# A change to a kernel

A Trainium2 kernel in raw Bass. Each change is traced through the code before it is run; then its result is given, and at the end why.

## The inputs

From the reference program:

~~~python
D_MODEL = 1024
BATCH = 1
SEQ = 256
DEPTH = 2
CTX_LEN = 256
GRID_W = 64
HEAD_DIM = 64
N_HEADS = 8
N_KV_HEADS = 2
GQA = N_HEADS // N_KV_HEADS
ATTN_WIDTH = N_HEADS * HEAD_DIM
KV_WIDTH = N_KV_HEADS * HEAD_DIM
WINDOW = 128
ATTN_BLOCK = 128
ATTN_SCALE = HEAD_DIM ** -0.5
ROPE_BASE = 10000.0
CONV_WIDTH = D_MODEL // 4
GM_WIDTH = D_MODEL // 4
GM_GROUPS = 4
GM_HEAD = GM_WIDTH // GM_GROUPS
CHUNK = 128
MIX_WIDTH = ATTN_WIDTH + CONV_WIDTH + GM_WIDTH
IN_WIDTH = ATTN_WIDTH + 2 * KV_WIDTH + 3 * CONV_WIDTH + 2 * GM_WIDTH
SPLIT_POINTS = (ATTN_WIDTH,
                ATTN_WIDTH + KV_WIDTH,
                ATTN_WIDTH + 2 * KV_WIDTH,
                ATTN_WIDTH + 2 * KV_WIDTH + CONV_WIDTH,
                ATTN_WIDTH + 2 * KV_WIDTH + 2 * CONV_WIDTH,
                ATTN_WIDTH + 2 * KV_WIDTH + 3 * CONV_WIDTH,
                ATTN_WIDTH + 2 * KV_WIDTH + 3 * CONV_WIDTH + GM_WIDTH)
N_GROUPS = 4
EXP_PER_GROUP = 8
TOP_K = 2
MOE_BLOCK = 128
def setup_inputs(seed=0):
    out = dict(first_inputs(seed))
    for name, value in second_inputs(seed + 1).items():
        if name != "x":
            out[name + "_2"] = value
    return out
def setup_inputs(seed=0):
    import zlib
    import numpy as np
    out = dict(_drawn_inputs(seed))
    spreads = {}
    factors = {'attn_sink': 8.0,
     'gm_bs': 5.396,
     'b_rg': 6.98,
     'b_re': 3.906,
     'swa_sinks_2': 8.0,
     'ssm_norm_w_2': 3.565,
     'norm_xq_w_2': 8.0,
     'norm_mem_w_2': 8.0}
    for name, (base, spread) in spreads.items():
        noise = np.random.default_rng([zlib.crc32(name.encode()), seed]).standard_normal(out[name].shape)
        drawn = base * np.exp(spread * noise) if base else spread * noise
        out[name] = __import__('jax').numpy.asarray(drawn.astype(out[name].dtype))
    for name, factor in factors.items():
        out[name] = (out[name] * factor).astype(out[name].dtype)
    return out
~~~

## The kernel

This version passes the check below. Parts that the changes do not touch are left out, as marked.

~~~python
from collections import defaultdict
from contextlib import ExitStack
import numpy as np
import concourse.bass as bass
from concourse import mybir
F32 = mybir.dt.float32
I32 = mybir.dt.int32
ALU = mybir.AluOpType
ACT = mybir.ActivationFunctionType
AX = mybir.AxisListType.X
P = 128
D = 1024
DC = D // P
DEPTH = 2
NX = 2
NH, HD, NKV = 8, 64, 2
GQA = NH // NKV
E = 32
NG, EPG = 4, 8
ALPHA = (2 * DEPTH) ** 0.25
EPS = 1e-6
QSCALE = HD ** -0.5
MEM_QSCALE = 256 ** -0.5
RING = 4
TILE = DC * 512
UNROLL = 4
OVERFLOW = tuple((2 * n - 1) // (P + 1) for n in (4 * P, 2 * P))
SLOT_BLOCKS = (8, 4)
XS_W = SLOT_BLOCKS[0] * P + P
ADA_TILES, IN_TILES, OUT_TILES, KV_TILES = 12, 4, 2, 4
IN2_TILES, OUT2_TILES, MEM_TILES = 12, 4, 5
STREAM = ("x0", "qb", "kb", "vb", "x1", "x2", "z0", "z1", "ga", "gb")
TURNED = ("x0", "x1", "x2", "qb", "kb")
_C = {}
_o = 0
for _n, _w in (("ident", 128), ("ustrict", 128), ("z0", 128), ("uincl", 128), ("ones", 128),
               ("z1", 128), ("causal", 128), ("none", 128), ("ge", 128), ("z2", 128),
               ("gt", 128), ("causal2", 128), ("iota", 128), ("tokid", 4), ("ropeA", 256),
               ("ropeB", 256)):
    _C[_n] = _o
    _o += _w
CONST_W = _o
def constants():
# ... lines 44 to 47 left out
    def put(name, v):
        v = np.asarray(v, np.float32)
        c[:, _C[name]:_C[name] + v.shape[1]] = v
    put("ident", i == j)
    put("ustrict", i < j)
    put("uincl", i <= j)
# ... lines 54 to 61 left out
    for t in range(NX):
# ... lines 63 to 65 left out
        col = (pos % 64).astype(np.float32)[:, None] * fr
        cos = np.concatenate([np.cos(row)] * 2 + [np.cos(col)] * 2, 1)
        sin = np.concatenate([-np.sin(row), np.sin(row), -np.sin(col), np.sin(col)], 1)
        o = _C["ropeA"] + t * 128
        c[:, o:o + 64], c[:, o + 64:o + 128] = cos, sin
        inv = np.float32(1.0) / (np.float32(10000.0) ** (np.arange(0, 64, 2, dtype=np.float32) / np.float32(64)))
        ang = pos.astype(np.float32)[:, None] * inv
        o = _C["ropeB"] + t * 128
        c[:, o:o + 64] = np.concatenate([np.cos(ang)] * 2, 1)
        c[:, o + 64:o + 128] = np.concatenate([-np.sin(ang), np.sin(ang)], 1)
    return c
def build(nc, d):
    with ExitStack() as ctx:
        program(nc, d, ctx)
def program(nc, d, ctx):
    def sb(name, shape, dt=F32):
        return ctx.enter_context(nc.sbuf_tensor(name, shape, dt))
    def sem(name):
        return ctx.enter_context(nc.semaphore(name))
    cst = sb("cst", [P, CONST_W])
    ring = sb("ring", [P, RING, DC, 512])
    S = sb("S", [P, 4, D])
    hb = sb("hb", [P, 4, D])
    hT = sb("hT", [P, 4 * D])
    modB = sb("modB", [P, 4, D])
# ... lines 91 to 100 left out
    SCR = 14900
    scr = sb("scr", [P, SCR])
    ps = ctx.enter_context(nc.psum_tensor("ps", [P, 8, 512], F32))
    def const(name, w=P, off=0):
        return cst[:, _C[name] + off:_C[name] + off + w]
    ident = const("ident")
    iota = const("iota")
    class Carve:
        def __init__(self, start=0):
            self.at = start
        def __call__(self, *shape):
            n = int(np.prod(shape))
            v = scr[:, self.at:self.at + n]
            self.at += n
            assert self.at <= SCR, self.at
            if len(shape) == 2:
                v = v.rearrange("p (a b) -> p a b", a=shape[0])
            if len(shape) == 3:
                v = v.rearrange("p (a b c) -> p a b c", a=shape[0], b=shape[1])
            return v
# ... lines 121 to 166 left out
    R = [cv(4, 128), cv(4, 128)]
    ov3 = cv(8, 32)
    ov4 = cv(8, 32)
    assert cv.at <= 4096, cv.at
    cv = Carve(4096)
    memT = cv(DC, 256)
# ... lines 173 to 182 left out
    kbT = cv(4, 256)
    xsn = scr[:, cv.at - 2048:cv.at].rearrange("p (a b) -> p a b", a=2)
    xp = cv(12, 259)
    xc = cv(12, 256)
# ... lines 187 to 192 left out
    W = sbuf_s
    W2 = sbuf_p
    cbm = sbuf_pT.rearrange("p a b c -> p (a b c)")[:, 0:512].rearrange("p (t g l) -> p t g l", t=2, g=2)
    stT = qaT.rearrange("p a b -> p (a b)").rearrange("p (g x) -> p g x", g=2)
    zB = modB[:, 0:2, :]
    gaB = modB[:, 2, :].rearrange("p (t x) -> p t x", t=2)
    gbB = modB[:, 3, :].rearrange("p (t x) -> p t x", t=2)
    mixB = hb[:, :, :].rearrange("p a b -> p (a b)").rearrange("p (t x) -> p t x", t=2)
    hB = S[:, 2:4, :]
    ydec = hB[:, 0, 0:512]
    class Cols:
        def __init__(self):
            self.at = 0
        def __call__(self, n):
            v = small[:, self.at:self.at + n]
            self.at += n
            assert self.at <= 1024
            return v
    col = Cols()
# ... lines 212 to 231 left out
    eacs = col(16)
    dst = col(16)
    cwB = col(48).rearrange("p (c k) -> p c k", c=12)
    cbB = col(12)
    ce = col(16).rearrange("p (c x) -> p c x", c=8)
    ov1 = col(8)
    nmem = col(16).rearrange("p (l c) -> p l c", l=2)
    mod_d = nc.dram_tensor("mod_scratch", (DEPTH, 2, 6 * D), F32, kind="Internal").ap()
    memT_d = nc.dram_tensor("memT_scratch", (DEPTH, P, 2048), F32, kind="Internal").ap()
    kv_d = nc.dram_tensor("kv_scratch", (DEPTH, P, TILE), F32, kind="Internal").ap()
    tok_d = nc.dram_tensor("tok_scratch", (512, D), F32, kind="Internal").ap()
    ys_d = nc.dram_tensor("ys_scratch", ((E + OVERFLOW[0]) * P, D), F32, kind="Internal").ap()
    ring_full = [sem(f"ring_full{i}") for i in range(RING)]
    acc_full, acc_free = sem("acc_full"), sem("acc_free")
    av_full, av_free = sem("av_full"), sem("av_free")
    mem_rows, mem_norm, mem_out, mem_in = sem("mem_rows"), sem("mem_norm"), sem("mem_out"), sem("mem_in")
    kv_out = sem("kv_out")
    norm_in, norm_used = sem("norm_in"), sem("norm_used")
    tp_full, tp_free = sem("tp_full"), sem("tp_free")
# ... lines 251 to 255 left out
    rows_out = sem("rows_out")
    mod_in = sem("mod_in")
# ... lines 258 to 289 left out
    def acc(n):
        return ps[:, n % 3, :]
    av_bank_ = ps[:, 3, :]
    def tpb(n):
        return ps[:, 4 + n % 2, :]
    def scb(n):
        return ps[:, 6 + n % 2, :]
    SEG_A = ADA_TILES + IN_TILES + OUT_TILES + KV_TILES
    SEG_B = IN2_TILES + OUT2_TILES + MEM_TILES
    baseA, baseM, baseB = [], [], []
# ... lines 300 to 316 left out
    def par_a(l, k):
        return 16 * (10 * l + k)
    def par_b(l):
        return 16 * (20 + 8 * (l + 1))
    def norm_b(l, k):
        return 16 * (2 * l + k + 1)
    def memory_tile(g):
        flat = ring[:, g % RING, :, :].rearrange("p c n -> p (c n)")
        return (flat[:, 0:2048].rearrange("p (c t) -> p c t", c=8),
                flat[:, 2048:4096].rearrange("p (t n) -> p t n", t=2))
    block = ctx.enter_context(nc.Block())
    @block.tensor
    def _(pe):
        T = defaultdict(int)
        mm = nc.tensor.matmul
        def acc_bank():
            if T["acc"] >= 3:
                pe.wait_ge(acc_free, T["acc"] - 2)
            T["acc"] += 1
            return acc(T["acc"] - 1)
        def av_bank():
            if T["av"] >= 1:
                pe.wait_ge(av_free, T["av"])
            T["av"] += 1
            return av_bank_
        def tp_bank():
            if T["tp"] >= 2:
                pe.wait_ge(tp_free, T["tp"] - 1)
            T["tp"] += 1
            return tpb(T["tp"] - 1)
        def sc_bank():
            if T["sc"] >= 2:
                pe.wait_ge(sc_free, T["sc"] - 1)
            T["sc"] += 1
            return scb(T["sc"] - 1)
        def tile(g):
            pe.wait_ge(ring_full[g % RING], 16 * (g // RING + 1))
            return ring[:, g % RING, :, :]
        def release(g):
            released[g] = (acc_full, T["acc"])
        def need(name, s, n=1):
            T[name] += n
            pe.wait_ge(s, T[name])
        def turn(chunks):
            bank = tp_bank()
            for i, c in enumerate(chunks):
                last = nc.tensor.transpose(bank[:, i * P:(i + 1) * P], c, ident)
            last.then_inc(tp_full, 1)
        def turn_rows(t, src, n):
            for c in range(0, n, 4):
                turn([src[:, (c + i) * P:(c + i + 1) * P] for i in range(min(4, n - c))])
        def rows_times(lhs, w, cols, n=DC):
            bank = acc_bank()
            for c in range(n):
                last = mm(bank[:, 0:cols], lhs(c), w(c), start=(c == 0), stop=(c == n - 1))
            last.then_inc(acc_full, 1)
        def attention(units, score, values, nkc, hw, fill=None, fills=0):
# ... lines 374 to 377 left out
            for i, (n, h) in enumerate(units):
# ... lines 379 to 382 left out
                if i < fills:
                    fill()
                pe.wait_ge(tp_free, T["tp"])
                if h % per == 0:
                    bank = av_bank()
# ... lines 388 to 393 left out
        def gqa_score(qT, kT, lo, hi):
            def score(n, h):
                bank = sc_bank()
                o = HD * (h % 2)
                mm(bank[:, 0:hi(n) - lo(n)], qT[o:o + HD, h // 2, n * P:(n + 1) * P],
                   kT[o:o + HD, h // GQA, lo(n):hi(n)], start=True, stop=True).then_inc(sc_full, 1)
            return score
        pe.wait_ge(const_in, 16 * 3)
        for l in range(DEPTH):
            g = baseA[l]
            nt = 4 if l < DEPTH - 1 else NX
            if l == 0:
                pe.wait_ge(c_ready, 1)
            for j in range(ADA_TILES):
                w = tile(g)
                bank = acc_bank()
                for c in range(DC):
                    for q in range(4):
                        last = mm(bank[32 * q:32 * q + 32, 0:P], cact32[:, c, :], w[:, c, q * P:(q + 1) * P],
                                  start=(c == 0), stop=(c == DC - 1))
                last.then_inc(acc_full, 1)
                release(g)
                g += 1
                if l == 0 and j == 5:
                    pe.wait_ge(mem_norm, 1)
                    for t in range(NX):
                        turn_rows(t, hb[:, t, :], DC)
            for t in range(4):
                need("h", h_ready)
                turn_rows(t, hb[:, t, :], DC)
            pe.wait_ge(tp_free, T["tp"])
            w = tile(g)
            for t in range(nt):
                rows_times(lambda c: hT8[:, c, t * P:(t + 1) * P], lambda c: w[:, c, :], 512)
            release(g)
# ... lines 429 to 448 left out
            for t in range(4):
# ... lines 450 to 452 left out
                turn([hb[:, t, 512 + i * P:512 + (i + 1) * P] for i in range(2)])
            pe.wait_ge(tp_free, T["tp"])
            need("v", v_ready)
            for t in range(nt):
# ... lines 457 to 468 left out
            for t in range(nt):
                need("h", h_ready)
                turn([hb[:, t, i * P:(i + 1) * P] for i in range(4)])
                turn([hb[:, t, (6 + i) * P:(7 + i) * P] for i in range(2)])
            pe.wait_ge(tp_free, T["tp"])
            need("v", v_ready)
            for j in range(OUT_TILES):
# ... lines 476 to 482 left out
            def memory_keys(k):
                w = tile(g + k // 2)
                bank = sc_bank()
                for q in range(2):
                    m = 2 * (k % 2) + q
                    for c in range(DC):
                        last = mm(bank[:, q * 256:(q + 1) * 256], w[:, c, m * P:(m + 1) * P], memT[:, c, :],
                                  start=(c == 0), stop=(c == DC - 1))
                last.then_inc(sc_full, 1)
                released[g + k // 2] = (sc_full, T["sc"])
            def memory_values(k):
                w = tile(g + 2 + k // 2)
                bank = sc_bank()
                t = k % 2
                for c in range(DC):
                    last = mm(bank, memT[:, c, t * P:(t + 1) * P], w[:, c, :], start=(c == 0), stop=(c == DC - 1))
                last.then_inc(sc_full, 1)
                released[g + 2 + k // 2] = (sc_full, T["sc"])
            for k in range(4):
                memory_keys(k)
            for t in range(nt):
                need("h", h_ready)
                turn_rows(t, hb[:, t, :], DC)
            pe.wait_ge(tp_free, T["tp"])
            pe.wait_ge(par_in, par_a(l, 10))
            for t in range(nt):
# ... lines 509 to 531 left out
            pe.wait_ge(av_free, T["av"])
            pe.wait_ge(tp_free, T["tp"])
            pe.wait_ge(sc_free, T["sc"])
            K0 = slot_blocks_before[l]
# ... lines 536 to 564 left out
            with pe.Fori(0, E // UNROLL) as i:
                for u in range(UNROLL):
                    p = u % 2
                    def moe_tile(k):
                        q = G0 + 3 * u + k
                        pe.wait_ge(ring_full[q % RING], i * 48 + 16 * (q // RING + 1))
                        return ring[:, q % RING, :, :]
                    b = i * UNROLL + (B0 + u)
                    pe.wait_ge(m_xc, i * UNROLL + (B0 + l + u + 1))
                    w = (moe_tile(0), moe_tile(1))
                    is_wide = pe.value_load(wide[0:1, bass.ds(i * UNROLL + u, 1)], min_val=0, max_val=1)
                    def up(flag):
                        for k, (bank, done) in enumerate(((p, m_h1), (2 + p, m_h3))):
                            products(bank, lambda c: w[k][:, c, :], DC, 512, lambda c: xgT[:, p, c, :],
                                     flag).then_inc(done, 1)
# ... lines 580 to 631 left out
        for l in range(DEPTH):
            g = baseB[l]
            for t in range(NX):
                need("h", h_ready)
                for c in (0, 4):
                    turn([hB[:, t, (c + i) * P:(c + i + 1) * P] for i in range(4)])
            pe.wait_ge(tp_free, T["tp"])
            def rows(g, t, cols, half=None):
                w = tile(g)
                if half in (None, 0):
                    T["open"] = acc_bank()
                for c in range(DC) if half is None else range(4 * half, 4 * half + 4):
                    last = mm(T["open"][:, 0:cols], hT16[:, c, t * P:(t + 1) * P], w[:, c, 0:cols],
                              start=(c == 0), stop=(c == DC - 1))
                if half in (None, 1):
                    last.then_inc(acc_full, 1)
                    release(g)
            def cols_T(g, part, half=None):
                w = tile(g)
                if half in (None, 0):
                    T["open"] = acc_bank()
                for q in range(2) if half is None else (half,):
                    m = 2 * part + q
                    for c in range(DC):
                        last = mm(T["open"][:, q * 256:(q + 1) * 256], w[:, c, m * P:(m + 1) * P], hT16[:, c, :],
                                  start=(c == 0), stop=(c == DC - 1))
                if half in (None, 1):
                    last.then_inc(acc_full, 1)
                    release(g)
            stream_at = g + 2
            def stream(k, half=None):
                (cols_T if STREAM[k // 2] in TURNED else lambda g, t, half: rows(g, t, 512, half))(
                    stream_at + k // 2, k % 2, half)
            def fill():
                stream(T["half"] // 2, T["half"] % 2)
                T["half"] += 1
# ... lines 668 to 673 left out
            for t in range(NX):
                need("qk", qk_ready)
                turn([mixB[:, t, i * P:(i + 1) * P] for i in range(4)])
                turn([mixB[:, t, 512 + i * P:512 + (i + 1) * P] for i in range(2)])
            pe.wait_ge(tp_free, T["tp"])
            attention([(n, h) for n in range(NX) for h in range(NH)],
                      gqa_score(qaT, kaT, lambda n: 0, lambda n: 256),
# ... lines 681 to 690 left out
            def fox_score(n, h):
                bank = sc_bank()
                o = HD * (h % 2)
                mm(bank[:, 0:256], qbT[o:o + HD, h // 2, n * P:(n + 1) * P], kbT[o:o + HD, h // 2, :],
                   start=True, stop=False)
                mm(bank[:, 0:256], spf[:, 0, h:h + 1].to_broadcast([P, P]), const("uincl", 256),
                   start=False, stop=False)
                mm(bank[:, 0:256], spf[:, 1, h:h + 1].to_broadcast([P, P]), const("z0", 256),
                   start=False, stop=True).then_inc(sc_full, 1)
# ... lines 700 to 715 left out
            need("v", v_ready)
            pe.wait_ge(tp_free, T["tp"])
            for q in range(2):
                bank = acc_bank()
                mm(bank, bmn[:, q * P:(q + 1) * P], xds[:, q * 512:(q + 1) * 512],
                   start=True, stop=True).then_inc(acc_full, 1)
            def decay(i):
                t, q4 = i // 4, i % 4
                bank = sc_bank()
                for q in range(4):
                    h = 4 * q4 + q
                    last = mm(bank[:, q * P:(q + 1) * P], dta[:, t, h:h + 1].to_broadcast([P, P]),
                              const("uincl"), start=True, stop=True)
                last.then_inc(sc_full, 1)
# ... lines 730 to 753 left out
            def mixed(n, t, k, bank):
                w = tile(g + 2 * k + n)
                for c in range(DC):
                    last = mm(bank, hT16[:, 8 * k + c, t * P:(t + 1) * P], w[:, c, :],
                              start=(k == 0 and c == 0), stop=(k == 1 and c == DC - 1))
                return last
            for t in range(NX):
                need("h", h_ready)
                for c in (0, 4):
                    turn([mixB[:, t, (c + i) * P:(c + i + 1) * P] for i in range(4)])
            pe.wait_ge(tp_free, T["tp"])
            banks = {}
            for n, t in ((0, 0), (0, 1), (1, 0)):
                banks[n, t] = acc_bank()
                mixed(n, t, 0, banks[n, t])
            for t in range(NX):
                need("h", h_ready)
                for c in (8, 12):
                    turn([mixB[:, t, (c + i) * P:(c + i + 1) * P] for i in range(4)])
            pe.wait_ge(tp_free, T["tp"])
            for n, t in ((0, 0), (0, 1), (1, 0)):
                mixed(n, t, 1, banks[n, t]).then_inc(acc_full, 1)
# ... lines 776 to 781 left out
            for t in range(NX):
                need("h", h_ready)
                for c in (0, 4):
                    turn([hB[:, t, (c + i) * P:(c + i + 1) * P] for i in range(4)])
            pe.wait_ge(tp_free, T["tp"])
            for j in range(2):
                for part in range(2):
                    cols_T(g + j, part)
            kmT, vm = memory_tile(g + 2)
            def mem_score(n, h):
                bank = sc_bank()
                for k in range(2):
                    last = mm(bank[:, 0:256], qmT[:, 2 * h + k, n * P:(n + 1) * P], kmT[:, 2 * h + k, :],
                              start=(k == 0), stop=(k == 1))
                last.then_inc(sc_full, 1)
# ... lines 797 to 801 left out
            for t in range(NX):
                need("h", h_ready)
                for c in (0, 4):
                    turn([mixB[:, t, (c + i) * P:(c + i + 1) * P] for i in range(4)])
            pe.wait_ge(tp_free, T["tp"])
            for j in range(2):
                for t in range(NX):
                    rows(g + 3 + j, t, 512)
    @block.sync
    def _(sp_):
        sp_.dma_start(cst[:, :], d["consts"]).then_inc(const_in, 16)
        sp_.dma_start(S[:, 0:2, :], d["x"].rearrange("(t p) n -> p t n", p=P)).then_inc(const_in, 16)
        sp_.dma_start(S[:, 2:4, :], d["ctx"].rearrange("(t p) n -> p t n", p=P)).then_inc(const_in, 16)
        def slot(g):
            if g >= RING:
                s, v = released[g - RING]
                sp_.wait_ge(s, v)
            return ring[:, g % RING, :, :].rearrange("p c n -> p (c n)")
        def dense(src, n, g):
            for i in range(n):
                dst = slot(g + i)
                sp_.dma_start(dst, src[i]).then_inc(ring_full[(g + i) % RING], 16)
        for l in range(DEPTH):
            dense(d["denseA"][l], SEG_A, baseA[l])
            G0, B0 = baseM[l], blocks_before[l]
            dense(d["moe"][l], 3 * UNROLL, G0)
            with sp_.Fori(0, E // UNROLL - 1) as i:
                for j in range(3 * UNROLL):
                    q = j - RING
                    s = (m_h1, m_h3, m_y)[q % 3]
                    sp_.wait_ge(s, i * UNROLL + (B0 + UNROLL + q // 3 + 1))
                    sp_.dma_start(ring[:, (G0 + j) % RING, :, :].rearrange("p c n -> p (c n)"),
                                  d["moe"][l][i * (3 * UNROLL) + (3 * UNROLL + j)]).then_inc(ring_full[(G0 + j) % RING], 16)
            o = ov[l]
            sp_.wait_ge(idx_ready, l + 1)
            n_over = sp_.value_load(ovid[0:1, 8:9], min_val=0, max_val=8)
            with sp_.If(n_over > 0):
                sp_.wait_ge(m_y, B0 + E)
                for j in range(OVERFLOW[l]):
                    if j > 0:
                        sp_.wait_ge(o["y"], j)
                    e = sp_.value_load(ovid[0:1, j:j + 1], min_val=0, max_val=E - 1)
                    for k, n in enumerate(("w1_in", "w3_in", "w2_in")):
                        sp_.dma_start(ring[:, (G0 + 3 * E + k) % RING, :, :].rearrange("p c n -> p (c n)"),
                                      d["moe"][l][e * 3 + k]).then_inc(o[n], 16)
                sp_.wait_ge(o["y"], OVERFLOW[l])
        for l in range(DEPTH):
            kv_at = IN2_TILES + OUT2_TILES + 2
            dense(d["denseB"][l], kv_at, baseB[l])
            at = baseB[l] + kv_at
            dst = slot(at)
            sp_.wait_ge(kv_out, 16 * (l + 1))
            sp_.dma_start(dst, kv_d[l]).then_inc(ring_full[at % RING], 16)
            dense(d["denseB"][l][kv_at:], SEG_B - kv_at - 1, at + 1)
        sp_.wait_ge(out_ready, 1)
        sp_.dma_start(d["out"].rearrange("(t p) n -> p t n", p=P), hb[:, 0:2, :]).then_inc(out_done, 16)
        sp_.wait_ge(out_done, 16)
    @block.gpsimd
    def _(pool):
        T = defaultdict(int)
        def load(dst, src, s):
            pool.dma_start(dst, src).then_inc(s, 16)
        def used(n=1):
            T["used"] += n
            pool.wait_ge(mod_used, T["used"])
        for p in range(2):
            load(idcol[0:1, p:p + 1], d["consts"].bitcast(I32)[0:1, 0:1], m_yw[p])
        load(hb[:, 0:2, :], d["mem_2"].rearrange("(t p) n -> p t n", p=P), mem_rows)
        load(nmem.rearrange("p l c -> p (l c)"), d["norm_mem_cols"], mem_rows)
        for l in range(DEPTH):
            nt = 4 if l < DEPTH - 1 else NX
            if l > 0:
                pool.wait_ge(phase, 2 * (2 * l))
            bada = d["b_ada"][l:l + 1, :].rearrange("a (n j x) -> a j n x", n=ADA_TILES, j=4)
            for j in range(4):
                load(mst[32 * j:32 * j + 32, :, :], bada[:, j, :, :].to_broadcast([32, ADA_TILES, P]), bada_in)
            if l == 0:
                load(cact[:, :, :].rearrange("p a b -> p (a b)"), d["cpack"], bada_in)
# ... lines 880 to 884 left out
            for half in range(2):
                T["rr"] += 1
                pool.wait_ge(rows_ready, T["rr"])
                sl = slice(half * ADA_TILES // 2, (half + 1) * ADA_TILES // 2)
                for r in range(2):
                    load(mod_d[l, r].rearrange("(n j x) -> j n x", n=ADA_TILES, j=4)[:, sl, :],
                         mst[r:P:32, sl, :], rows_out)
                T["ro"] += 32
                pool.wait_ge(rows_out, T["ro"])
                if half == 0:
                    for r in range(2):
                        for k in range(2):
                            load(modB[:, 2 * r + k, :],
                                 mod_d[l, r:r + 1, k * D:(k + 1) * D].to_broadcast([P, D]), mod_in)
            load(gmw.rearrange("p a b -> p (a b)"), d["gm_ws"][l], par_in)
            used()
            for r in range(2 if nt == 4 else 1):
                load(modB[:, r, :], mod_d[l, r:r + 1, 2 * D:3 * D].to_broadcast([P, D]), mod_in)
            used()
            for r in range(2 if nt == 4 else 1):
                for k in range(2):
                    load(modB[:, 2 * r + k, :],
                         mod_d[l, r:r + 1, (3 + k) * D:(4 + k) * D].to_broadcast([P, D]), mod_in)
            load(lnB[:, 0, :], d["ln2_g"][l:l + 1, :].to_broadcast([P, D]), par_in)
# ... lines 909 to 920 left out
            for r in range(2 if nt == 4 else 1):
                load(modB[:, r, :], mod_d[l, r:r + 1, 5 * D:6 * D].to_broadcast([P, D]), mod_in)
            pool.wait_ge(tok_out, T["to"])
            pool.wait_ge(idx_ready, l + 1)
            B0, K0 = blocks_before[l], slot_blocks_before[l]
            for k in range(SLOT_BLOCKS[l]):
                if k >= 4:
                    pool.wait_ge(rows_T, 3 * (K0 + k - 3))
                pool.indirect_dma_start(hb[:, k % 4, :], None, tok_d,
                                        bass.IndirectOffsetOnAxis(ap=slot_tok[:, k:k + 1], axis=0)
                                        ).then_inc(rows_in[k % 4], 16)
            with pool.Fori(0, E // UNROLL) as i:
                for u in range(UNROLL):
                    pool.wait_ge(m_ye, i * UNROLL + (B0 + u + 1))
                    pool.dma_start(ys_d[bass.ds(i * (UNROLL * P) + u * P, P), :],
                                   ysb[:, u % 2, :]).then_inc(m_yw[u % 2], 16)
            for p in range(2):
# ... lines 938 to 956 left out
        def mixer_params(l):
            load(lnB[:, 1, :], d["ssm_norm_w_2"][l:l + 1, :].to_broadcast([P, D]), par_in)
            load(snk, d["swa_sinks_2"][l:l + 1, :].to_broadcast([P, NH]), par_in)
            load(bfd[:, 0:8], d["b_forget_2"][l:l + 1, :].to_broadcast([P, 8]), par_in)
            load(bfd[:, 8:24], d["dt_bias_2"][l:l + 1, :].to_broadcast([P, 16]), par_in)
            load(aneg, d["a_log_2"][l:l + 1, :].to_broadcast([P, 16]), par_in)
            load(dskip, d["d_skip_2"][l:l + 1, :].to_broadcast([P, 16]), par_in)
            load(cwB.rearrange("p a b -> p (a b)"), d["conv_w_2"][l], par_in)
            load(cbB, d["conv_b_2"][l], par_in)
# ... lines 966 to 979 left out
    def _(act):
        T = defaultdict(int)
        A = nc.scalar.activation
        def copy_turned(out, n, scale=None):
            T["tp"] += 1
            act.wait_ge(tp_full, T["tp"])
            src = tpb(T["tp"] - 1)[:, 0:n * P].rearrange("p (c x) -> p c x", c=n)
            A(out, src, ACT.Copy, scale=1.0 if scale is None else scale).then_inc(tp_free, 1)
        def for_dve(f):
            T["d2a"] += 1
            act.wait_ge(dve_to_act, T["d2a"])
            f().then_inc(act_to_dve, 1)
# ... lines 992 to 1004 left out
        def leave():
            for_dve(lambda: A(mx[:, 1:2], mx[:, 1:2], ACT.Copy))
            act.wait_ge(act_to_dve, T["d2a"])
            act.sem_inc(phase, 1)
        for l in range(DEPTH):
            nt = 4 if l < DEPTH - 1 else NX
            if l == 0:
# ... lines 1012 to 1015 left out
                A(ce, cact[:, :, :], ACT.Exp, scale=-1.0).then_inc(c_exp, 1)
                act.wait_ge(mem_rows, 32)
                for t in range(NX):
                    last = A(hb[:, 2 + t, :], hb[:, t, :], ACT.Square, accum_out=rstd[:, t:t + 1])
                last.then_inc(act_to_dve, 1)
                for_dve(lambda: A(rstd[:, 0:NX], rstd[:, 0:NX], ACT.Sqrt))
                T["d2a"] += 1
                act.wait_ge(dve_to_act, T["d2a"])
                for t in range(NX):
                    last = A(hb[:, t, :], hb[:, t, :], ACT.Copy, scale=rstd[:, t:t + 1])
                last.then_inc(mem_norm, 1)
                act.wait_ge(tp_free, 4)
                for k in range(DEPTH):
                    act.dma_start(memT_d[k], hT[:, 2048 * k:2048 * (k + 1)]).then_inc(mem_out, 16)
                T["tp"] += 4
                act.wait_ge(mem_out, 32)
            for t in range(4):
                for c in (0, 4):
                    copy_turned(hT8[:, c:c + 4, t * P:(t + 1) * P], 4)
            for t in range(4):
                if t < nt:
                    copy_turned(qTA[:, :, t * P:(t + 1) * P], 4, QSCALE)
                copy_turned(kTA[:, :, t * P:(t + 1) * P], 2)
            for_dve(lambda: A(guv[:, 0:nt, :], guv[:, 0:nt, :], ACT.Gelu_apprx_tanh))
# ... lines 1040 to 1048 left out
            def memory_out(k):
                act.wait_ge(sc_full, T["sc"] + 1)
                A(kv_new[:, k // 4, (k % 4) * 512:(k % 4 + 1) * 512] if k < 4 else
                  kv_new[:, 1, (k % 2) * D + (k - 4) // 2 * 512:(k % 2) * D + (k - 4) // 2 * 512 + 512],
                  scb(T["sc"]), ACT.Copy).then_inc(sc_free, 1)
                T["sc"] += 1
# ... lines 1055 to 1074 left out
            def expert_tokens(p, index, done):
                at = act.value_load(starts[0:1, index], min_val=0, max_val=SLOT_BLOCKS[l] * P)
                A(xgT[:, p, 0:3, :], xs_lo[:, :, bass.ds(at, P)], ACT.Copy)
                A(xgT[:, p, 3:8, :], xs_hi[:, :, bass.ds(at, P)], ACT.Copy).then_inc(done, 1)
            expert_tokens(0, slice(0, 1), m_xc)
            with act.Fori(0, E // UNROLL) as i:
# ... lines 1081 to 1102 left out
        def silu(buf):
            for_dve(lambda: A(buf, buf, ACT.Silu))
        def softplus_exps(i):
            if i == 1:
                for_dve(lambda: A(sp[1][:, :, :], sp[1][:, :, :], ACT.Exp, scale=-1.0))
                for_dve(lambda: A(aneg, aneg, ACT.Exp))
# ... lines 1109 to 1146 left out
    def _(dve):
        T = defaultdict(int)
        V = nc.vector
        def step(ins):
            T["dve"] += 1
            ins.then_inc(dve_step, 1)
            dve.wait_ge(dve_step, T["dve"])
        def go(ins):
            T["dve"] += 1
            ins.then_inc(dve_step, 1)
        def done():
            dve.wait_ge(dve_step, T["dve"])
        def tell(ins, s):
            T[s.name] += 1
            ins.then_inc(s, 1)
            dve.wait_ge(s, T[s.name])
        def tt(out, a, b, op):
            return V.tensor_tensor(out, a, b, op)
        def ts(out, a, s1, s2, op0, op1=None):
            if op1 is None:
                return V.tensor_scalar(out, a, s1, None, op0)
            return V.tensor_scalar(out, a, s1, s2, op0, op1)
        def stt(out, a, s, b, op0, op1):
            return V.scalar_tensor_tensor(out=out, in0=a, scalar=s, in1=b, op0=op0, op1=op1)
        def acc_job():
            T["acc"] += 1
            dve.wait_ge(acc_full, T["acc"])
            return acc(T["acc"] - 1)
        def read(ins):
            tell(ins, acc_free)
        def by_act(ins=None):
            if ins is None:
                ins = V.tensor_copy(mx[:, 1:2], mx[:, 0:1])
            ins.then_inc(dve_to_act, 1)
            T["a2d"] += 1
            dve.wait_ge(act_to_dve, T["a2d"])
# ... lines 1183 to 1198 left out
        def av_job():
            T["av"] += 1
            dve.wait_ge(av_full, T["av"])
            return av_bank_
        def attention(units, nk, masks, cq, sink, heads, hw, finish, extra=None):
            per = 512 // hw
            lag = min(2, per // 2)
            def close(i):
                n, hq = units[i][0], units[i][1] // per
                hs = slice(hq * per, (hq + 1) * per)
                dve.wait_ge(p_ready, T["p"] + i + 1)
                if sink:
                    step(tt(esk, snk, nm[:, n, hs], ALU.add))
                    by_act()
                    step(tt(rsum[:, n, hs], rsum[:, n, hs], esk, ALU.add))
                step(V.reciprocal(rinv[:, n, hs], rsum[:, n, hs]))
                bank = av_job().rearrange("p (h x) -> p h x", h=per)
                finish(n, hq, bank, rinv[:, n, hs].unsqueeze(2).to_broadcast([P, per, hw]))
# ... lines 1217 to 1245 left out
            T["p"] += len(units)
        def layer_norm(nt, src, width):
            for t in range(nt):
                for c in range(0, width, 512):
                    k = c // 512
                    step(V.bn_stats(bst[:, 6 * k:6 * k + 6], src(t)[:, c:min(width, c + 512)]))
                step(V.bn_aggr(mv[:, t, :], bst[:, 0:6 * ((width + 511) // 512)]))
            by_act(ts(rstd[:, 0:nt], mv[:, 0:nt, 1], EPS, None, ALU.add))
            step(V.reciprocal(rstd[:, 0:nt], rstd[:, 0:nt]))
        def norm_affine(nt):
            layer_norm(nt, lambda t: S[:, t, :], D)
            for t in range(nt):
                go(ts(S[:, t, :], S[:, t, :], mv[:, t, 0:1], rstd[:, t:t + 1], ALU.subtract, ALU.mult))
            done()
            for k, op in ((0, ALU.mult), (1, ALU.add)):
                for t in range(nt):
                    go(tt(S[:, t, :], S[:, t, :], lnB[:, k, :], op))
                done()
        def rms(src, scratch):
            for t in range(NX):
                step(tt(scratch(t), src(t), src(t), ALU.mult))
                step(V.tensor_reduce(rstd[:, t:t + 1], scratch(t), AX, ALU.add))
            by_act(ts(rstd[:, 0:NX], rstd[:, 0:NX], 1.0 / D, EPS, ALU.mult, ALU.add))
            step(V.reciprocal(rstd[:, 0:NX], rstd[:, 0:NX]))
        def leave():
            by_act()
            dve.sem_inc(phase, 1)
            T["phase"] += 2
            dve.wait_ge(phase, T["phase"])
        def modulate(nt, s):
            for t in range(nt):
                r = 2 * (t // 2)
                step(stt(hb[:, t, :], modB[:, r + 1, :], 1.0, S[:, t, :], ALU.add, ALU.mult))
                tell(tt(hb[:, t, :], hb[:, t, :], modB[:, r, :], ALU.add), s)
        step(V.memset(mx[:, :], 0.0))
        step(V.memset(small[:, 1023:1024], 0.0))
# ... lines 1282 to 1288 left out
        for l in range(DEPTH):
            nt = 4 if l < DEPTH - 1 else NX
            dve.wait_ge(bada_in, 16 * (5 + 4 * l))
            for j in range(ADA_TILES):
                bank = acc_job()
                read(tt(mst[:, j, :], bank[:, 0:P], mst[:, j, :], ALU.add))
                if j % 6 == 5:
                    tell(V.tensor_copy(mx[0:1, 1:2], mx[0:1, 0:1]), rows_ready)
                if l == 0 and j == 5:
                    T["a2d"] += 1
                    dve.wait_ge(act_to_dve, T["a2d"])
                    by_act(ts(rstd[:, 0:NX], rstd[:, 0:NX], 1.0 / D, EPS, ALU.mult, ALU.add))
                    V.reciprocal(rstd[:, 0:NX], rstd[:, 0:NX]).then_inc(dve_to_act, 1)
                    for i in range(4):
                        t, c = i // 2, 4 * (i % 2)
                        dve.wait_ge(tp_full, i + 1)
                        for k in range(DEPTH):
                            wide_mem = hT[:, 2048 * k:2048 * (k + 1)].rearrange("p (c t) -> p c t", c=DC)
                            ins = tt(wide_mem[:, c:c + 4, t * P:(t + 1) * P],
                                     tpb(i).rearrange("p (c x) -> p c x", c=4),
                                     nmem[:, k, c:c + 4].unsqueeze(2).to_broadcast([P, 4, P]), ALU.mult)
                            tell(ins, tp_free) if k == 1 else go(ins)
                    done()
            T["mod"] += 16 * 4
            dve.wait_ge(mod_in, T["mod"])
            modulate(4, h_ready)
            tell(V.tensor_copy(mx[0:1, 1:2], mx[0:1, 0:1]), mod_used)
            for t in range(nt):
                bank = acc_job()
# ... lines 1318 to 1364 left out
            def put_rows(n, hq, bank, inv):
                tell(tt(hb[:, n, 0:512].rearrange("p (h x) -> p h x", h=NH), bank, inv, ALU.mult), av_free)
                tell(V.tensor_copy(mx[:, 1:2], mx[:, 0:1]), h_ready)
# ... lines 1368 to 1405 left out
            def bc(v, n):
                return v[:, 0:nt].unsqueeze(2).to_broadcast([P, nt, n])
            def io(n, off=0):
                return iota[:, off:off + n].unsqueeze(1).to_broadcast([P, nt, n])
            def first_max(out, val, m, tmp, tmp1, n):
                step(V.tensor_reduce(m[:, 0:nt], val, AX, ALU.max))
                step(tt(tmp, val, bc(m, n), ALU.is_equal))
                step(ts(tmp, tmp, -64.0, None, ALU.mult))
                step(tt(tmp, tmp, io(n), ALU.add))
                step(V.tensor_reduce(tmp1[:, 0:nt], tmp, AX, ALU.min))
                step(tt(out, tmp, bc(tmp1, n), ALU.is_equal))
# ... lines 1417 to 1598 left out
            def conv(j, k):
                for c in range(4 * j, 4 * j + 4):
                    y = xc[:, c, :]
                    if k == 3:
                        go(ts(y, xp[:, c, 3:259], cwB[:, c, 3:4], cbB[:, c:c + 1], ALU.mult, ALU.add))
                    else:
                        go(stt(y, xp[:, c, k:k + 256], cwB[:, c, k:k + 1], y, ALU.mult, ALU.add))
                done()
# ... lines 1607 to 1633 left out
            def beside_a(i):
                softplus(i)
                if i >= 4 and i % 2 == 0:
                    take(i // 2 - 1)
                if i in (9, 11, 13, 15):
                    conv(0, (3, 0, 1, 2)[(i - 9) // 2])
            def beside_b(i):
                if i >= 4 and i % 2 == 0:
                    take(i // 2 + 7)
                if 5 <= i < 13:
                    conv(1 + (i - 5) // 4, (3, 0, 1, 2)[(i - 5) % 4])
# ... lines 1645 to 1655 left out
            def put_a(n, hq, bank, inv):
                out = mixB[:, n, 0:512].rearrange("p (h x) -> p h x", h=NH)
                tell(tt(out, bank, inv, ALU.mult), av_free)
# ... lines 1659 to 1665 left out
            def put_b(n, hq, bank, inv):
                out = mixB[:, n, 512:1024].rearrange("p (h x) -> p h x", h=NH)
                tell(tt(out, bank, inv, ALU.mult), av_free)
# ... lines 1669 to 1749 left out
            def put_m(n, hq, bank, inv):
                out = mixB[:, n, hq * 512:(hq + 1) * 512].rearrange("p (h x) -> p h x", h=2)
                tell(tt(out, bank, inv, ALU.mult), av_free)
                if hq == 1:
                    tell(V.tensor_copy(mx[:, 1:2], mx[:, 0:1]), h_ready)
# ... lines 1755 to 1765 left out
        tell(V.tensor_copy(mx[:, 1:2], mx[:, 0:1]), out_ready)
def _tile(w):
    out = np.zeros((P, DC, 512), w.dtype)
    out[:, :, :w.shape[1]] = w.reshape(DC, P, -1).transpose(1, 0, 2)
    return out.reshape(P, TILE)
def _cols(w, n=512):
    return [_tile(w[:, i:i + n]) for i in range(0, w.shape[1], n)]
def _layout(a):
    o = {"consts": constants()}
    o["x"], o["ctx"], o["mem_2"] = a["x"][0], a["ctx"][0], a["mem_2"][0]
    o["cpack"] = np.stack([a["c"][0].reshape(DC, P).T, a["c_ctx"].reshape(DC, P).T], 2).reshape(P, 2 * DC)
    dA, dB, moe = [], [], []
    for l in range(DEPTH):
        w = a["w_in"][l]
        dA.append(np.stack(
            _cols(a["w_ada"][l])
            + [_tile(w[:, 0:512]), _tile(np.concatenate([w[:, 512:768], w[:, 1536:1792]], 1)),
               _tile(np.concatenate([w[:, 1792:2048], w[:, 768:1024]], 1)), _tile(w[:, 1024:1536])]
            + _cols(a["w_out"][l]) + _cols(a["w_mk_2"][l]) + _cols(a["w_mv_2"][l])))
        w = a["w_in_2"][l]
        o2 = a["w_out_2"][l]
        dB.append(np.stack(
            [_tile(np.concatenate([w[:, 512:768], w[:, 2816:2824], w[:, 5896:5912]], 1)), _tile(w[:, 0:512])]
            + [_tile(w[:, i:i + 512]) for i in (4360, 1280, 1792, 2304, 4872, 5384, 3336, 3848, 768, 2824)]
            + [_tile(o2[k * D:(k + 1) * D, n * 512:(n + 1) * 512]) for k in range(2) for n in range(2)]
            + _cols(a["w_mq_2"][l]) + _cols(a["w_mo_2"][l])))
    o["denseA"], o["denseB"] = np.stack(dA), np.stack(dB)
    moe = np.empty((DEPTH, E, 3, P, TILE), np.float32)
    for k, n in enumerate(("w1", "w3")):
        moe[:, :, k] = a[n].reshape(DEPTH, E, DC, P, 512).transpose(0, 1, 3, 2, 4).reshape(DEPTH, E, P, TILE)
    moe[:, :, 2] = a["w2"].reshape(DEPTH, E, 4, P, D).transpose(0, 1, 3, 2, 4).reshape(DEPTH, E, P, TILE)
    o["moe"] = moe.reshape(DEPTH, 3 * E, P, TILE)
    for n in ("b_ada", "attn_sink", "ln1_g", "ln1_b", "ln2_g", "ln2_b", "norm_mix_w_2", "ssm_norm_w_2",
              "swa_sinks_2", "b_forget_2", "dt_bias_2", "a_log_2", "d_skip_2", "norm_xq_w_2",
              "final_norm_w_2"):
        o[n] = a[n]
    o["norm_mem_cols"] = a["norm_mem_w_2"].reshape(DEPTH, DC, P).transpose(2, 0, 1).reshape(P, DEPTH * DC)
    o["gm_ws"] = a["gm_ws"].transpose(0, 3, 1, 2).reshape(DEPTH, P, 4 * P)
    o["gm_bs"] = a["gm_bs"].transpose(0, 2, 1)
    o["conv_w"] = a["conv_w"].reshape(DEPTH, 3, 2, P).transpose(0, 3, 2, 1).reshape(DEPTH, P, 6)
    o["conv_w_2"] = a["conv_w_2"].reshape(DEPTH, 4, 12, P).transpose(0, 3, 2, 1).reshape(DEPTH, P, 48)
    o["conv_b_2"] = a["conv_b_2"].reshape(DEPTH, 12, P).transpose(0, 2, 1)
    wr = np.concatenate([a["w_rg"], a["w_re"]], 2)
    o["w_route"] = wr.reshape(DEPTH, DC, P, 36).transpose(0, 2, 1, 3).reshape(DEPTH, P, DC * 36)
    o["b_route"] = np.concatenate([a["b_rg"], a["b_re"]], 1)
    return o
def kernel(**inputs):
# ... lines 1813 to 1816 left out
    for name, v in _layout({k: np.asarray(v) for k, v in inputs.items()}).items():
        v = np.ascontiguousarray(v)
        arrays[f"in_{name}"] = v
        d[name] = nc.dram_tensor(f"in_{name}", v.shape, mybir.dt.from_np(v.dtype), kind="ExternalInput").ap()
    d["out"] = nc.dram_tensor("out_0", (NX * P, D), F32, kind="ExternalOutput").ap()
    build(nc, d)
    r = _run(nc, [arrays], core_ids=[0])
    return r.results[0]["out_0"].reshape(1, NX * P, D)
~~~

## The check

Each version is built for the chip and then run in the instruction-level simulator with its race detector on. The run must end, and the outputs must be finite and agree with the reference within bounds. A version can fail by a data race, a semaphore race, a deadlock, NaN or inf, wrong values, a read of memory that it has not written, or a refusal by the build. The simulator fills memory that was never written with NaN and refuses most reads of bytes that still belong to an earlier tile.

## Change 1, to the kernel above

~~~diff
--- before.py
+++ after.py
@@ -31,6 +31,8 @@
 IN2_TILES, OUT2_TILES, MEM_TILES = 12, 4, 5
 STREAM = ("x0", "qb", "kb", "vb", "x1", "x2", "z0", "z1", "ga", "gb")
 TURNED = ("x0", "x1", "x2", "qb", "kb")
+MEM_KV = (16, 17, 18, 19)
+ORDER_B = (1, 0, 9, 3, 4, 5, 10, 11, 7, 8, 2, 6, 12, 14, 13, 15, 20, 21, 22, 23)
 _C = {}
 _o = 0
 for _n, _w in (("ident", 128), ("ustrict", 128), ("z0", 128), ("uincl", 128), ("ones", 128),
@@ -199,6 +201,7 @@
     gbB = modB[:, 3, :].rearrange("p (t x) -> p t x", t=2)
     mixB = hb[:, :, :].rearrange("p a b -> p (a b)").rearrange("p (t x) -> p t x", t=2)
     hB = S[:, 2:4, :]
+    nmem_rows = modB[0:DEPTH * DC, 0, 0:P]
     ydec = hB[:, 0, 0:512]
     class Cols:
         def __init__(self):
@@ -416,6 +419,8 @@
                 g += 1
                 if l == 0 and j == 5:
                     pe.wait_ge(mem_norm, 1)
+                    nc.tensor.transpose(tp_bank()[:, 0:DEPTH * DC], nmem_rows,
+                                        ident[0:DEPTH * DC, 0:DEPTH * DC]).then_inc(tp_full, 1)
                     for t in range(NX):
                         turn_rows(t, hb[:, t, :], DC)
             for t in range(4):
@@ -820,11 +825,12 @@
         def dense(src, n, g):
             for i in range(n):
                 dst = slot(g + i)
-                sp_.dma_start(dst, src[i]).then_inc(ring_full[(g + i) % RING], 16)
+                sp_.dma_start(dst, src(i)).then_inc(ring_full[(g + i) % RING], 16)
         for l in range(DEPTH):
-            dense(d["denseA"][l], SEG_A, baseA[l])
+            dense(lambda i: d["denseA"][l][i] if i < SEG_A - KV_TILES else d["denseB"][l][MEM_KV[i - SEG_A + KV_TILES]],
+                  SEG_A, baseA[l])
             G0, B0 = baseM[l], blocks_before[l]
-            dense(d["moe"][l], 3 * UNROLL, G0)
+            dense(lambda i: d["moe"][l][i], 3 * UNROLL, G0)
             with sp_.Fori(0, E // UNROLL - 1) as i:
                 for j in range(3 * UNROLL):
                     q = j - RING
@@ -847,12 +853,12 @@
                 sp_.wait_ge(o["y"], OVERFLOW[l])
         for l in range(DEPTH):
             kv_at = IN2_TILES + OUT2_TILES + 2
-            dense(d["denseB"][l], kv_at, baseB[l])
+            dense(lambda i: d["denseB"][l][ORDER_B[i]], kv_at, baseB[l])
             at = baseB[l] + kv_at
             dst = slot(at)
             sp_.wait_ge(kv_out, 16 * (l + 1))
             sp_.dma_start(dst, kv_d[l]).then_inc(ring_full[at % RING], 16)
-            dense(d["denseB"][l][kv_at:], SEG_B - kv_at - 1, at + 1)
+            dense(lambda i: d["denseB"][l][ORDER_B[kv_at + i]], SEG_B - kv_at - 1, at + 1)
         sp_.wait_ge(out_ready, 1)
         sp_.dma_start(d["out"].rearrange("(t p) n -> p t n", p=P), hb[:, 0:2, :]).then_inc(out_done, 16)
         sp_.wait_ge(out_done, 16)
@@ -867,7 +873,7 @@
         for p in range(2):
             load(idcol[0:1, p:p + 1], d["consts"].bitcast(I32)[0:1, 0:1], m_yw[p])
         load(hb[:, 0:2, :], d["mem_2"].rearrange("(t p) n -> p t n", p=P), mem_rows)
-        load(nmem.rearrange("p l c -> p (l c)"), d["norm_mem_cols"], mem_rows)
+        load(nmem_rows, d["norm_mem_w_2"].rearrange("l (c p) -> (l c) p", p=P), mem_rows)
         for l in range(DEPTH):
             nt = 4 if l < DEPTH - 1 else NX
             if l > 0:
@@ -892,6 +898,8 @@
                 T["ro"] += 32
                 pool.wait_ge(rows_out, T["ro"])
                 if half == 0:
+                    if l == 0:
+                        pool.wait_ge(tp_full, 1)
                     for r in range(2):
                         for k in range(2):
                             load(modB[:, 2 * r + k, :],
@@ -1024,10 +1032,10 @@
                 for t in range(NX):
                     last = A(hb[:, t, :], hb[:, t, :], ACT.Copy, scale=rstd[:, t:t + 1])
                 last.then_inc(mem_norm, 1)
-                act.wait_ge(tp_free, 4)
+                act.wait_ge(tp_free, 5)
                 for k in range(DEPTH):
                     act.dma_start(memT_d[k], hT[:, 2048 * k:2048 * (k + 1)]).then_inc(mem_out, 16)
-                T["tp"] += 4
+                T["tp"] += 5
                 act.wait_ge(mem_out, 32)
             for t in range(4):
                 for c in (0, 4):
@@ -1299,13 +1307,15 @@
                     dve.wait_ge(act_to_dve, T["a2d"])
                     by_act(ts(rstd[:, 0:NX], rstd[:, 0:NX], 1.0 / D, EPS, ALU.mult, ALU.add))
                     V.reciprocal(rstd[:, 0:NX], rstd[:, 0:NX]).then_inc(dve_to_act, 1)
+                    dve.wait_ge(tp_full, 1)
+                    tell(V.tensor_copy(nmem.rearrange("p l c -> p (l c)"), tpb(0)[:, 0:DEPTH * DC]), tp_free)
                     for i in range(4):
                         t, c = i // 2, 4 * (i % 2)
-                        dve.wait_ge(tp_full, i + 1)
+                        dve.wait_ge(tp_full, i + 2)
                         for k in range(DEPTH):
                             wide_mem = hT[:, 2048 * k:2048 * (k + 1)].rearrange("p (c t) -> p c t", c=DC)
                             ins = tt(wide_mem[:, c:c + 4, t * P:(t + 1) * P],
-                                     tpb(i).rearrange("p (c x) -> p c x", c=4),
+                                     tpb(i + 1).rearrange("p (c x) -> p c x", c=4),
                                      nmem[:, k, c:c + 4].unsqueeze(2).to_broadcast([P, 4, P]), ALU.mult)
                             tell(ins, tp_free) if k == 1 else go(ins)
                     done()
@@ -1781,14 +1791,16 @@
             _cols(a["w_ada"][l])
             + [_tile(w[:, 0:512]), _tile(np.concatenate([w[:, 512:768], w[:, 1536:1792]], 1)),
                _tile(np.concatenate([w[:, 1792:2048], w[:, 768:1024]], 1)), _tile(w[:, 1024:1536])]
-            + _cols(a["w_out"][l]) + _cols(a["w_mk_2"][l]) + _cols(a["w_mv_2"][l])))
+            + _cols(a["w_out"][l])))
         w = a["w_in_2"][l]
         o2 = a["w_out_2"][l]
         dB.append(np.stack(
-            [_tile(np.concatenate([w[:, 512:768], w[:, 2816:2824], w[:, 5896:5912]], 1)), _tile(w[:, 0:512])]
-            + [_tile(w[:, i:i + 512]) for i in (4360, 1280, 1792, 2304, 4872, 5384, 3336, 3848, 768, 2824)]
-            + [_tile(o2[k * D:(k + 1) * D, n * 512:(n + 1) * 512]) for k in range(2) for n in range(2)]
-            + _cols(a["w_mq_2"][l]) + _cols(a["w_mo_2"][l])))
+            [_tile(w[:, 0:512]), _tile(np.concatenate([w[:, 512:768], w[:, 2816:2824], w[:, 5896:5912]], 1)),
+             _tile(w[:, 768:1280]), _tile(w[:, 1280:1792]), _tile(w[:, 1792:2304]), _tile(w[:, 2304:2816]),
+             _tile(w[:, 2824:3336]), _tile(w[:, 3336:3848]), _tile(w[:, 3848:4360]), _tile(w[:, 4360:4872]),
+             _tile(w[:, 4872:5384]), _tile(w[:, 5384:5896])]
+            + [_tile(o2[k * D:(k + 1) * D, n * 512:(n + 1) * 512]) for n in range(2) for k in range(2)]
+            + _cols(a["w_mk_2"][l]) + _cols(a["w_mv_2"][l]) + _cols(a["w_mq_2"][l]) + _cols(a["w_mo_2"][l])))
     o["denseA"], o["denseB"] = np.stack(dA), np.stack(dB)
     moe = np.empty((DEPTH, E, 3, P, TILE), np.float32)
     for k, n in enumerate(("w1", "w3")):
@@ -1796,10 +1808,9 @@
     moe[:, :, 2] = a["w2"].reshape(DEPTH, E, 4, P, D).transpose(0, 1, 3, 2, 4).reshape(DEPTH, E, P, TILE)
     o["moe"] = moe.reshape(DEPTH, 3 * E, P, TILE)
     for n in ("b_ada", "attn_sink", "ln1_g", "ln1_b", "ln2_g", "ln2_b", "norm_mix_w_2", "ssm_norm_w_2",
-              "swa_sinks_2", "b_forget_2", "dt_bias_2", "a_log_2", "d_skip_2", "norm_xq_w_2",
+              "swa_sinks_2", "b_forget_2", "dt_bias_2", "a_log_2", "d_skip_2", "norm_xq_w_2", "norm_mem_w_2",
               "final_norm_w_2"):
         o[n] = a[n]
-    o["norm_mem_cols"] = a["norm_mem_w_2"].reshape(DEPTH, DC, P).transpose(2, 0, 1).reshape(P, DEPTH * DC)
     o["gm_ws"] = a["gm_ws"].transpose(0, 3, 1, 2).reshape(DEPTH, P, 4 * P)
     o["gm_bs"] = a["gm_bs"].transpose(0, 2, 1)
     o["conv_w"] = a["conv_w"].reshape(DEPTH, 3, 2, P).transpose(0, 3, 2, 1).reshape(DEPTH, P, 6)
~~~

### Trace

1. The hunks in order.
 - Constants: `MEM_KV` and `ORDER_B`, which are host file indices.
 - `nmem_rows = modB[0:16, 0, 0:128]`, a view of modB.
 - PE at l=0, j=5: one transpose into `tp_bank()`, incrementing tp_full.
 - `dense` now takes a function; denseA, moe and denseB sources are re-indexed (ring, ring_full).
 - Pool: loads nmem_rows from `norm_mem_w_2` on mem_rows; waits tp_full 1 before the first modB loads.
 - Act: tp counts 4 become 5.
 - DVE: copies bank 4 to nmem, incrementing tp_free; later waits and banks shift by one.
 - Layout: denseA loses mk and mv; denseB becomes 24 tiles; `norm_mem_cols` goes and `norm_mem_w_2` is added.

2. Does `ORDER_B` reproduce the old stream? The old order by column start was: concat, 0, 4360, 1280, 1792, 2304, 4872, 5384, 3336, 3848, 768, 2824. The new file is 0:0, 1:concat, 2:768, 3:1280, 4:1792, 5:2304, 6:2824, 7:3336, 8:3848, 9:4360, 10:4872, 11:5384. Entries 1, 0, 9, 3, 4, 5, 10, 11, 7, 8, 2, 6 give concat, 0, 4360, 1280, 1792, 2304, 4872, 5384, 3336, 3848, 768, 2824. All twelve match, and the new slices are each 512 wide (5384:5896).

3. The output tiles: the old order ran k outer, n inner: (k0,n0), (k0,n1), (k1,n0), (k1,n1). The new file runs n outer: 12=(n0,k0), 13=(n0,k1), 14=(n1,k0), 15=(n1,k1). `ORDER_B` reads 12, 14, 13, 15, which is the old order, and `mixed` reads `tile(g + 2 * k + n)`. The swap of 13 and 14 is therefore needed and present.

4. The memory tiles: 16,17 are mk, 18,19 mv, 20,21 mq, 22,23 mo. kv_at is 12+4+2=18, so positions 16 and 17 take `ORDER_B` 20, 21 (mq). The kv tile sits at stream position 18. The tail is SEG_B-kv_at-1 = 21-18-1 = 2 tiles, `ORDER_B[18]`=22 and `[19]`=23 (mo). The last index, 19, is in range.

5. Segment A: SEG_A is 12+4+2+4=22. For i=0..17, denseA[i], which now holds 12+4+2=18 tiles. For i=18, `MEM_KV[18-22+4]`=MEM_KV[0]=16; for i=21, MEM_KV[3]=19. PE reads keys at `g + k // 2` and values at `g + 2 + k // 2`, so mk, mk, mv, mv is the wanted order. The lambdas capture `l`, but `dense` calls them inside the same iteration, so late binding has no effect. Slots, releases and ring_full counts do not move.

6. The new load: `norm_mem_w_2` is (2, 1024), as its removed reshape showed. "l (c p) -> (l c) p" gives row l*8+c, 128 floats each, contiguous in DRAM; the destination is 16 partitions by 128. It increments mem_rows by 16, so mem_rows still reaches 32 from two loads, and act waits the full `mem_rows, 32`. The Trainium skill's DMA page says that only the full count shows data has landed; this wait requires both full counts.

7. Is nmem_rows landed before PE reads it? PE waits `mem_norm, 1`, incremented by act after its `mem_rows, 32`. The chain is DMA, act, PE. The identity is under `const_in, 16 * 3`, waited at PE's start. Only partitions 0..15 are read, all written by that load.

8. Is the transpose legal? The input is [16, 128], identity [16, 16], output [128, 16]; both SBUF operands start at partition 0, contraction 16. The output is 16 fp32 columns in one bank, and all operands are fp32. Its in.T @ identity yields column l*8+c, row p, that is norm_mem_w[l, c*128+p], which is nmem's "p l c" layout.

9. Bank trips. PE: n=0 uses bank 4 (nmem); n=1 bank 5; n=2 bank 4 after `tp_free >= 1`; n=3 bank 5 after 2; n=4 bank 4 after 3. DVE: waits tp_full 1, reads tpb(0), tp_free 1; i=0 waits tp_full 2, reads tpb(1), tp_free 2; i=1 waits 3, reads tpb(2)=bank 4, tp_free 3; i=2 waits 4, reads bank 5, tp_free 4; i=3 waits 5, reads tpb(4)=bank 4, tp_free 5. PE's overwrite of bank 4 at n=2 follows the nmem read, and at n=4 it follows i=1's read. No two engines meet in a bank here.

10. Does DVE read nmem stale? `tell` waits tp_free at 1 after the copy; before act's increments begin, only DVE raises tp_free, so that wait means the copy is complete. The PSUM source is a single tensor input, and the destination is SBUF.

11. The changed act counts: `act.wait_ge(tp_free, 5)` covers the last multiply, then T["tp"]=5. Its first copy_turned waits tp_full 6 and reads tpb(5)=bank 5. PE stands at T["tp"]=5 too, so its next turn writes tpb(5) after tp_free 4. The parity flips on both sides together. Any tp use in left-out lines of PE or act would run off the same counters where it calls the printed helpers; lines not printed are not judged. With 4 left in act's `T["tp"]`, the offset would be wrong, but both places were changed.

12. Does pool overwrite nmem_rows too early? The first modB writes at l=0 are in `if half == 0`, now behind `pool.wait_ge(tp_full, 1)`. The first tp_full increment rides on the nmem transpose itself, and all tp_full increments come from PE in order, so 1 means that transpose has completed. The earlier DMA into the same bytes is ordered through mem_rows, act, mem_norm, PE, tp_full. Both write-after-read and write-after-write are covered.

13. Could that wait form a cycle? tp_full 1 needs mem_norm, which needs act's exchange with DVE at j=5 and mem_rows 32. Pool issued those loads before reaching the wait. DVE sends rows_ready at j=5 before its exchange. PE's j=5 matmuls need acc_free, which DVE has provided. None of these needs modB or mod_in; DVE waits mod_in only after all twelve jobs. No cycle appears in the printed lines.

14. Are there other readers of modB or of `norm_mem_cols`? Layer-B names zB, gaB, gbB are views used much later. modulate at l=0 waits mod_in 64, by which time modB is fully rewritten. The removed `norm_mem_cols` had one printed reader, replaced in the same hunk; `norm_mem_w_2` is added to the list that fills `o`, and the kernel declares every entry of it.

15. Weighing: the tile permutation is exact, the tp counters on PE, DVE and act all move by one, and operands are legal. The riskiest new access is the temporary placement of the norm rows in modB, closed by `pool.wait_ge(tp_full, 1)` and by PE's wait on mem_norm. The remaining doubt is a hidden fixed bank or tp count in left-out lines. The forecast is a pass.

Verdict before the run: it passes the check (chance of passing: 90 in 100).

### Result

The version passed the check. It also gave the right result on a Trainium2 chip.

## Why change 1 passed

A near version failed with a data race:

~~~text
RaceCondition: Single-core race (core 0)
WRITE(modB) without proper synchronization with prior op READ(modB) which is PE instruction #193, but this WRITE is only synchronized with PE instructions through #192. The current op is SDMA packets on SWDGE queue 0 (qPoolDynamic) engines 0,1,2,3,4,5,6,7,8,9,10,11,12,13,14,15 (#16 on engine 0).
Prior Instruction I-256 :  PE Matmult wait:S[mem_norm]>=1 out=[dt.float32@ps_set+2048:[[4096, 128], [1, 16]]] in=[dt.float32@cst_set:[[2180, 16], [1, 16]], dt.float32@modB_set:[[4096, 16], [1, 128]]] start_tensor_calc=True stop_tensor_calc=True is_transpose=True tile_size=(32, 128) tile_position=(0, 0)  update:S[tp_full]++1
[cut]
~~~

From that version to this one:

~~~diff
--- before.py
+++ after.py
@@ -899,4 +899,6 @@
                 pool.wait_ge(rows_out, T["ro"])
                 if half == 0:
+                    if l == 0:
+                        pool.wait_ge(tp_full, 1)
                     for r in range(2):
                         for k in range(2):
~~~

The norm rows borrow `nmem_rows = modB[0:DEPTH * DC, 0, 0:P]`, and Pool later loads shift and scale rows into modB, one of them over the same bytes. Nothing else makes Pool wait for PE's transpose of them: before the loads Pool waits on `rows_ready`, which covers the first six jobs, and on `rows_out`.

Those jobs are 6 tiles of 8 chunks by 4 matmuls, 192 PE instructions, and the new transpose comes next. The near version's message gives exactly that: the WRITE(modB) is ordered only through #192, while the READ(modB) is #193. Its printed operand, 16 partitions by 128 of modB into ps+2048, with `update:S[tp_full]++1`, names the transpose.

`pool.wait_ge(tp_full, 1)` closes it. All printed tp_full increments come from PE, and the first rides on this transpose, so value 1 means it has completed; the Trainium skill's PSUM page states that engine-attached updates fire on completion. The read side is closed too: act waits `mem_rows, 32`, the full count of both loads, and PE waits `mem_norm`.

The deciding rule comes from the code and the message: a DMA over bytes an engine reads must wait until that read is known to be complete. The chip run gave the right result; the near version on a chip is not run.

The trace in hindsight. Step 12 decided it: it names `pool.wait_ge(tp_full, 1)` and follows the order of both the read and the earlier load. One phrase is false. Step 14, "replaced in the same hunk": `norm_mem_cols` leaves the layout in the last hunk, while its load is replaced in Pool's hunk of loads. The other numbers recount: bank trips, tile order, 22 and 21 tiles. Steps 11 and 15 left tp counts on unprinted lines open, and step 13 could judge only printed lines; the pass settles both for this program.

To carry over. When a change parks data in a buffer that a later DMA overwrites, check that the DMA's queue waits on the completion of the last engine read, not merely on work the same engine issued before it.
